# A change to a kernel

A Trainium2 kernel in raw Bass. Each change is traced through the code before it is run; then its result is given, and at the end why.

## The inputs

From the reference program:

~~~python
D_MODEL = 1024
BATCH = 1
SEQ = 1024
DEPTH = 2
N_MIXERS = 2
HEAD_DIM = 64
N_ATTN_HEADS = D_MODEL // (2 * HEAD_DIM)
ATTN_QK_DIM = 2 * N_ATTN_HEADS * HEAD_DIM
ATTN_V_DIM = N_ATTN_HEADS * 2 * HEAD_DIM
NA_HEADS = D_MODEL // HEAD_DIM
GRID_W = 64
NA_KH = 8
NA_KW = 16
D_FF = 2816
CONV_W = 3
Q_BLOCK = 128
LN_EPS = 1e-5
RMS_EPS = 1e-5
kernel_name = "hybrid_diffattn_natten_convffn_deepnorm"
_drawn_inputs = setup_inputs
def setup_inputs(seed: int = 0) -> dict:
    key = jax.random.key(seed)
    ks = jax.random.split(key, 20)
    n_a = (DEPTH + 1) // 2
    n_b = DEPTH // 2
    beta = (8.0 * DEPTH) ** -0.25
    sd = D_MODEL ** -0.5
    nrm = jax.random.normal
    x = nrm(ks[0], (BATCH, SEQ, D_MODEL), jnp.float32)
    attn_w_qk = nrm(ks[1], (n_a, D_MODEL, 2 * ATTN_QK_DIM), jnp.float32) * sd
    attn_w_v = nrm(ks[2], (n_a, D_MODEL, ATTN_V_DIM), jnp.float32) * (sd * beta)
    attn_w_qkv = jnp.concatenate([attn_w_qk, attn_w_v], axis=-1)
    attn_w_o = nrm(ks[3], (n_a, ATTN_V_DIM, D_MODEL), jnp.float32) * (ATTN_V_DIM ** -0.5 * beta)
    attn_lambda = nrm(ks[4], (n_a, 4, HEAD_DIM), jnp.float32) * 0.1
    attn_subln_g = 1.0 + 0.02 * nrm(ks[5], (n_a, 2 * HEAD_DIM), jnp.float32)
    na_dim = NA_HEADS * HEAD_DIM
    na_w_qk = nrm(ks[6], (n_b, D_MODEL, 2 * na_dim), jnp.float32) * sd
    na_w_v = nrm(ks[7], (n_b, D_MODEL, na_dim), jnp.float32) * (sd * beta)
    na_w_qkv = jnp.concatenate([na_w_qk, na_w_v], axis=-1)
    na_b_qkv = 0.01 * nrm(ks[8], (n_b, 3 * na_dim), jnp.float32)
    na_rpb = 0.05 * nrm(ks[9], (n_b, NA_HEADS, 2 * NA_KH - 1, 2 * NA_KW - 1), jnp.float32)
    na_w_o = nrm(ks[10], (n_b, na_dim, D_MODEL), jnp.float32) * (na_dim ** -0.5 * beta)
    na_b_o = 0.01 * nrm(ks[11], (n_b, D_MODEL), jnp.float32)
    ffn_w_in = nrm(ks[12], (DEPTH, D_MODEL, 2 * D_FF), jnp.float32) * (sd * beta)
    ffn_b_in = 0.01 * nrm(ks[13], (DEPTH, 2 * D_FF), jnp.float32)
    ffn_conv_w = nrm(ks[14], (DEPTH, CONV_W, 2 * D_FF), jnp.float32) * (CONV_W ** -0.5)
    ffn_conv_b = 0.01 * nrm(ks[15], (DEPTH, 2 * D_FF), jnp.float32)
    ffn_w_out = nrm(ks[16], (DEPTH, D_FF, D_MODEL), jnp.float32) * (D_FF ** -0.5 * beta)
    ffn_b_out = 0.01 * nrm(ks[17], (DEPTH, D_MODEL), jnp.float32)
    ln_g = 1.0 + 0.02 * nrm(ks[18], (DEPTH, 2, D_MODEL), jnp.float32)
    ln_b = 0.02 * nrm(ks[19], (DEPTH, 2, D_MODEL), jnp.float32)
    return {"x": x, "attn_w_qkv": attn_w_qkv, "attn_w_o": attn_w_o,
            "attn_lambda": attn_lambda, "attn_subln_g": attn_subln_g,
            "na_w_qkv": na_w_qkv, "na_b_qkv": na_b_qkv, "na_rpb": na_rpb,
            "na_w_o": na_w_o, "na_b_o": na_b_o,
            "ffn_w_in": ffn_w_in, "ffn_b_in": ffn_b_in, "ffn_conv_w": ffn_conv_w,
            "ffn_conv_b": ffn_conv_b, "ffn_w_out": ffn_w_out, "ffn_b_out": ffn_b_out,
            "ln_g": ln_g, "ln_b": ln_b}
def setup_inputs(seed=0):
    import zlib
    import numpy as np
    out = dict(_drawn_inputs(seed))
    spreads = {}
    factors = {'attn_lambda': 24.162,
     'attn_subln_g': 8.0,
     'na_b_qkv': 8.0,
     'na_rpb': 49.261,
     'na_b_o': 8.0,
     'ffn_b_in': 25.325,
     'ffn_conv_b': 26.348,
     'ffn_b_out': 5.55}
    for name, (base, spread) in spreads.items():
        noise = np.random.default_rng([zlib.crc32(name.encode()), seed]).standard_normal(out[name].shape)
        drawn = base * np.exp(spread * noise) if base else spread * noise
        out[name] = __import__('jax').numpy.asarray(drawn.astype(out[name].dtype))
    for name, factor in factors.items():
        out[name] = (out[name] * factor).astype(out[name].dtype)
    return out
~~~

## The kernel

This version passes the check below. Parts that the changes do not touch are left out, as marked.

~~~python
import math
from contextlib import ExitStack
import concourse.bass as bass
from concourse import mybir
F32 = mybir.dt.float32
F32R = mybir.dt.float32r
ALU = mybir.AluOpType
ACT = mybir.ActivationFunctionType
P = 128
BANK = 512
LEFT = 48
READY_HEADS = 2
# ... lines 13 to 15 left out
class Mem:
# ... lines 17 to 22 left out
    def sb(self, name, shape, dt=F32):
        return self.ctx.enter_context(self.nc.sbuf_tensor(f"{self.prefix}_{name}", shape, dt))
# ... lines 25 to 29 left out
    def ps(self, name, shape):
        return self.ctx.enter_context(self.nc.psum_tensor(f"{self.prefix}_{name}", shape, F32))
    def sem(self, name):
        self.sems.append(self.nc.alloc_semaphore(f"{self.prefix}_{name}"))
        return self.sems[-1]
def column_tile(w, start):
    return w.rearrange("(k p) n -> p k n", p=P)[:, :, bass.ds(start, P)]
class Prefetch:
    def __init__(self, m, wraw, tiles):
        self.wraw, self.tiles, self.done = wraw, tiles, m.sem("prefetched")
# ... lines 40 to 45 left out
    def wait(self, eng):
        eng.wait_ge(self.done, 16 * len(self.tiles))
class FirstHeads:
    def __init__(self, nc, m, raw, OT, XTh, XTl, tiles):
        self.nc, self.raw, self.OT, self.XTh, self.XTl, self.tiles = nc, raw, OT, XTh, XTl, tiles
# ... lines 51 to 61 left out
def diff_attention_stage(nc, x, w_qkv, lam_vec, subln_g, rpb, Z, OT, XTh, XTl, ident, S, lambda_init, shared_raw, next_tiles):
    D = w_qkv.shape[0]
    KT = D // P
# ... lines 65 to 80 left out
    with ExitStack() as ctx:
        m = Mem(nc, ctx, "da")
        wraw = shared_raw[:].rearrange("p s (k n) -> p s k n", k=KT)
        prefetch = Prefetch(m, shared_raw, next_tiles)
        wh = m.sb("wh", [P, 3, KT, P], F32R)
        wl = m.sb("wl", [P, 3, KT, P], F32R)
        raw = m.sb("raw", [P, 3, S])
# ... lines 88 to 129 left out
        w_high, w_low = m.sem("w_high"), m.sem("w_low")
# ... lines 131 to 154 left out
        def _(sp):
# ... lines 156 to 222 left out
        def _(pool):
# ... lines 224 to 297 left out
        def _(pe):
# ... lines 299 to 466 left out
        def _(act):
# ... lines 468 to 522 left out
            def ready_o(i, q):
                act.wait_ge(pv_done, i + 1)
                nc.scalar.activation(sq[:], pb[:, 0:QW], ACT.Square).then_inc(sq_ready, 1)
                nc.scalar.activation(og[:, q % 2], pb[:, 0:QW], ACT.Copy, scale=gsub[:, 1:2]).then_inc(og_ready, 1)
            def stacks(h, after):
# ... lines 528 to 530 left out
                for c in range(2):
                    a = slice(c * DH, (c + 1) * DH)
                    nc.scalar.activation(KH[a, c], raw[a, 1], ACT.Copy).then_inc(stack_high, 1)
                    nc.scalar.activation(QS[a, c], raw[a, 0], ACT.Copy).then_inc(stack_high, 1)
# ... lines 535 to 589 left out
        def _(dve):
            def x_low_part(t):
                dve.wait_ge(x_high, t + 1)
                at = (slice(None), slice(None), slice(t * P, (t + 1) * P))
                nc.vector.tensor_tensor(out=XTl[at], in0=xp[t], in1=XTh[at].bitcast(F32), op=ALU.subtract).then_inc(x_low, 1)
            def w_low_part(j):
                dve.wait_ge(w_high, j + 1)
                nc.vector.tensor_tensor(out=wl[:, j], in0=wraw[:, j % 2], in1=wh[:, j].bitcast(F32),
                                        op=ALU.subtract).then_inc(w_low, 1)
# ... lines 599 to 608 left out
            for i in range(2):
                nc.vector.tensor_tensor_reduce(out=lamp[:, i], in0=lamv[:, 2 * i * DH:(2 * i + 1) * DH],
                                               in1=lamv[:, (2 * i + 1) * DH:(2 * i + 2) * DH], scale=1.0, scalar=0.0,
                                               op0=ALU.mult, op1=ALU.add, accum_out=lams[:, i:i + 1]).then_inc(lam_dots, 1)
            nc.vector.tensor_scalar(gsub[:, 1:2], gsub[:, 0:1], 1.0 - lambda_init, None, ALU.mult).then_inc(g_ready, 1)
            def take_low(i, high, out):
                dve.wait_ge(t_high, i + 1)
                nc.vector.tensor_tensor(out=out, in0=tb[:], in1=high.bitcast(F32), op=ALU.subtract).then_inc(t_low, 1)
            def take_map(h, qt):
                at = (slice(None), (qt // 2) % 2, slice(None), slice((qt % 2) * P, (qt % 2 + 1) * P))
                take_low(t_index(h, qt), ATh[at], ATl[at])
            def combine(n, b):
                dve.wait_ge(scaled, n + 1)
                nc.vector.scalar_tensor_tensor(out=E[:, b, 0], in0=E[:, b, 0], scalar=rden[:, b, 0:1], in1=E[:, b, 1],
                                               op0=ALU.mult, op1=ALU.add).then_inc(combined, 1)
            def finish_o(h, q, out):
# ... lines 625 to 628 left out
                nc.vector.tensor_tensor(out=ostage[:, q % 2], in0=out[:, QW:2 * QW], in1=og[:, q % 2], op=ALU.mult).then_inc(o_ready, 1)
            def mean_square(i, out):
                dve.wait_ge(sum_done, i + 1)
                nc.vector.tensor_scalar(ms[:], out[:, QW:QW + 2], 1.0 / P, RMS_EPS, ALU.mult, ALU.add).then_inc(ms_ready, 1)
            def stacks(h):
                for c in range(2):
                    a, b = slice(c * DH, (c + 1) * DH), slice((1 - c) * DH, (2 - c) * DH)
                    dve.wait_ge(stack_high, 4 * h + 2 * c + 1)
                    nc.vector.tensor_tensor(out=KL[a, c], in0=raw[a, 1], in1=KH[a, c].bitcast(F32),
                                            op=ALU.subtract).then_inc(stack_low, 1)
                    dve.wait_ge(stack_high, 4 * h + 2 * c + 2)
                    nc.vector.tensor_tensor(out=QS[b, c], in0=raw[a, 0], in1=QS[a, c].bitcast(F32),
                                            op=ALU.subtract).then_inc(stack_low, 1)
# ... lines 642 to 654 left out
            def late_map(n):
                at = (slice(None), (n + QT) // 2 % 2, slice(None), slice((n % 2) * P, (n % 2 + 1) * P))
# ... lines 657 to 713 left out
            nc.vector.scalar_tensor_tensor(out=neglam[:], in0=lams[:, 3:4], scalar=-lambda_init, in1=lams[:, 2:3],
                                           op0=ALU.add, op1=ALU.subtract).then_inc(lam_ready, 1)
# ... lines 716 to 719 left out
class Norm:
    EPS = 1e-5
    def __init__(self, nc, m, X, g, b, XTh, XTl, ident, turned_psum, finished, gb=None):
        self.nc, self.X, self.g, self.b = nc, X, g, b
        self.XTh, self.XTl, self.ident, self.tp, self.finished = XTh, XTl, ident, turned_psum, finished
        TT, self.D = X.shape[1:]
        self.gb = m.sb("gb", [P, 2, self.D]) if gb is None else gb
        self.stats = m.sb("stats", [P, self.D // BANK, 6])
        self.mv = m.sb("mv", [P, TT, 2])
        self.ve = m.sb("ve", [P, TT])
        self.rstd = m.sb("rstd", [P, TT])
# ... lines 731 to 742 left out
        self.low_done = m.sem("low_done")
# ... lines 744 to 748 left out
    def load(self, sp):
        for i, v in enumerate((self.g, self.b)):
            sp.dma_start(self.gb[:, i], v.rearrange("(o d) -> o d", o=1).to_broadcast([P, self.D])).then_inc(self.gb_in, 16)
    def statistics(self, dve, t):
        nc = self.nc
        for i in range(self.D // BANK):
            nc.vector.bn_stats(self.stats[:, i], self.X[:, t, i * BANK:(i + 1) * BANK]).then_inc(self.stats_done, 1)
# ... lines 756 to 759 left out
    def gain(self, dve, t):
        if t == 0:
            dve.wait_ge(self.gb_in, 32)
        x = self.X[:, t]
        self.nc.vector.scalar_tensor_tensor(out=x, in0=x, scalar=self.mv[:, t, 0:1], in1=self.gb[:, 0], op0=ALU.subtract,
                                            op1=ALU.mult).then_inc(self.gained, 1)
    def finish(self, dve, t):
        dve.wait_ge(self.gained, t + 1)
        dve.wait_ge(self.rooted, t + 1)
        x = self.X[:, t]
        self.nc.vector.scalar_tensor_tensor(out=x, in0=x, scalar=self.rstd[:, t:t + 1], in1=self.gb[:, 1], op0=ALU.mult,
# ... lines 771 to 778 left out
    def scale(self, act, t):
        act.wait_ge(self.gained, t + 1)
        act.wait_ge(self.rooted, t + 1)
        self.nc.scalar.activation(self.X[:, t], self.X[:, t], ACT.Copy, scale=self.rstd[:, t:t + 1]).then_inc(self.scaled, 1)
    def shift(self, pool, t):
        pool.wait_ge(self.scaled, t + 1)
        self.nc.gpsimd.tensor_tensor(out=self.X[:, t], in0=self.X[:, t], in1=self.gb[:, 1], op=ALU.add).then_inc(self.shifted, 1)
    def turn(self, pe, t):
        self.wait_y(pe, t)
        if t >= 2:
            pe.wait_ge(self.low_done, t - 1)
        for k in range(self.D // P):
            last = self.nc.tensor.transpose(self.tp[t % 2][:, k], self.X[:, t, k * P:(k + 1) * P], self.ident[:])
        last.then_inc(self.turned, 1)
    def high(self, act, t):
        act.wait_ge(self.turned, t + 1)
        self.nc.scalar.activation(self.XTh[:, :, t * P:(t + 1) * P], self.tp[t % 2][:], ACT.Copy).then_inc(self.high_done, 1)
    def low(self, dve, t):
        dve.wait_ge(self.high_done, t + 1)
# ... lines 798 to 804 stand in the diff
        m = Mem(nc, ctx, name)
# ... lines 806 to 812 stand in the diff
        sums += [pg[t % 2][:] for t in range(FIRST, TT)]
        FINISHED = (TT - 2, TT - 1)
        norm = Norm(nc, m, X, g, b, XTh, XTl, ident, tp, FINISHED)
        w_in = [m.sem(f"w_in{i}") for i in range(2)]
        o_in = [m.sem(f"o_in{i}") for i in range(2)]
        x_in = [m.sem(f"x_in{t}") for t in range(TT)]
# ... lines 819 to 824 stand in the diff
        TURNS = {4: [0], 5: [1, 2], 6: [3, 4], 7: [5, 6, 7]}
        @block.sync
        def _(sp):
            def load_head(k):
                sp.dma_start(oraw[:, k % 2], OT[k * P:(k + 1) * P, :]).then_inc(o_in[k % 2], 16)
            for k in range(READY_HEADS, READY_HEADS + 2):
                load_head(k)
            for k in range(2, KT):
                if k == 2:
                    sp.wait_ge(first_low, 1)
                else:
                    sp.wait_ge(w_low, k - 2)
                sp.dma_start(raw[:, k % 2], w_o[k * P:(k + 1) * P, :]).then_inc(w_in[k % 2], 16)
# ... lines 838 to 840 left out
            for t in range(TT):
                sp.dma_start(X[:, t], x[t * P:(t + 1) * P, :]).then_inc(x_in[t], 16)
                if t == 0:
                    norm.load(sp)
            sp.wait_ge(w_low, KT - 1)
            prefetch.start(sp)
            prefetch.wait(sp)
        @block.gpsimd
        def _(pool):
            norm.set_power(pool)
            for k in range(1, KT):
                pool.wait_ge(w_high, k + 1)
                nc.gpsimd.tensor_tensor(out=wl[:, k], in0=raw[:, k % 2], in1=wh[:, k].bitcast(F32),
                                        op=ALU.subtract).then_inc(w_low, 1)
# ... lines 855 to 860 stand in the diff
                    biased(t)
            pool.wait_ge(norm.gb_in, 32)
            for t in range(TT):
                norm.root(pool, t)
                if b_o is not None and t == 0:
# ... lines 866 to 879 stand in the diff
                for n, (o, w) in enumerate(((XTh, wh), (XTh, wl), (XTl, wh))):
                    for half in range(D // BANK):
                        last = nc.tensor.matmul(sums[t][:, half * BANK:(half + 1) * BANK],
                                                o[:, k, t * P:(t + 1) * P], w[:, k, half * BANK:(half + 1) * BANK],
# ... lines 884 to 889 stand in the diff
                else:
                    pe.wait_ge(w_low, k)
                if k >= READY_HEADS:
                    pe.wait_ge(o_low, k - READY_HEADS + 1)
                for t in range(FIRST):
                    products(t, k)
            for t in range(FIRST, TT):
                pe.wait_ge(summed, t - FIRST + 1 if t < FIRST + 2 else t - 1)
                for k in range(KT):
                    products(t, k)
# ... lines 900 to 906 stand in the diff
                act.dma_start(bias[:], b_o.rearrange("(o d) -> o d", o=1).to_broadcast([P, D])).then_inc(bias_in, 16)
            for k in range(KT):
                if k >= 2:
                    act.wait_ge(w_in[k % 2], 16 * (k // 2))
                nc.scalar.activation(wh[:, k], raw[:, k % 2], ACT.Copy).then_inc(w_high, 1)
                if k < READY_HEADS:
                    continue
                act.wait_ge(o_in[k % 2], 16 * ((k - READY_HEADS) // 2 + 1))
                nc.scalar.activation(XTh[:, k], oraw[:, k % 2], ACT.Copy).then_inc(o_high, 1)
            for t in range(3):
                norm.scale(act, t)
            for t in range(FIRST, TT):
                for u in NORMS[t]:
# ... lines 920 to 925 stand in the diff
            dve.wait_ge(w_high, 1)
            nc.vector.tensor_tensor(out=wl[:, 0], in0=raw[:, 0], in1=wh[:, 0].bitcast(F32), op=ALU.subtract).then_inc(first_low, 1)
            for k in range(READY_HEADS, KT):
                dve.wait_ge(o_high, k - READY_HEADS + 1)
                nc.vector.tensor_tensor(out=XTl[:, k], in0=oraw[:, k % 2], in1=XTh[:, k].bitcast(F32),
                                        op=ALU.subtract).then_inc(o_low, 1)
            def add(t):
                dve.wait_ge(product, t + 1)
                dve.wait_ge(x_in[t], 16)
                nc.vector.scalar_tensor_tensor(out=X[:, t], in0=X[:, t], scalar=alpha, in1=sums[t], op0=ALU.mult,
                                               op1=ALU.add).then_inc(summed, 1)
            def normed(t):
                dve.wait_ge(summed, t + 1)
                if b_o is not None:
                    if t >= FIRST:
                        if t == FIRST:
                            dve.wait_ge(bias_in, 16)
                        nc.vector.tensor_tensor(out=X[:, t], in0=X[:, t], in1=bias[:], op=ALU.add).then_inc(with_bias, 1)
                    dve.wait_ge(with_bias, t + 1)
                norm.statistics(dve, t)
                norm.gain(dve, t)
                if t in FINISHED:
                    norm.finish(dve, t)
            for t in range(FIRST):
                add(t)
            for t in range(3):
                normed(t)
            add(4), normed(3), norm.low(dve, 0)
            add(5), normed(4), norm.low(dve, 1), norm.low(dve, 2), normed(5)
            add(6), normed(6), norm.low(dve, 3), norm.low(dve, 4)
            add(7), normed(7)
# ... lines 957 to 963 stand in the diff
    HK = KT // 2
    S = TT * P
    NT = 2 * FT
    PLAIN = 1
    NS = FT - PLAIN
    GROUPS = FT // 2 - 2
    OUTS = TT * (D // BANK)
    LAST = GROUPS * OUTS
    SLOTS = 4
# ... lines 973 to 975 left out
    with ExitStack() as ctx:
        m = Mem(nc, ctx, name)
        prefetch = None if last_layer else Prefetch(m, wraw, next_tiles)
        Rh = m.sb("Rh", [P, SLOTS, BANK], F32R)
        Rl, Rf = m.sb_two_names("Rl", [P, SLOTS, BANK])
        WDh, WDhf = m.sb_two_names("WDh", [P, 2, D])
        WDl, WDf = m.sb_two_names("WDl", [P, 2, D])
        H = m.sb("H", [P, 2, S + 2])
        C = m.sb("C", [P, 2, S])
        part = m.sb("part", [P, 2, BANK])
        par = m.sb("par", [P, 5, NT])
        centre = m.sb("centre", [P, 2, NT])
        delta = m.sb("delta", [P, 2, FT])
        plus = m.sb("plus", [P, P], F32R)
# ... lines 990 to 998 stand in the diff
        norm = Norm(nc, m, X, g, b, XTh, XTl, ident, ph, FINISHED, gain_rows)
        piece_in = [m.sem(f"piece_in{i}") for i in range(4)]
        quad_sum, quad_high, quad_low = m.sem("quad_sum"), m.sem("quad_high"), m.sem("quad_low")
        down_in = [m.sem(f"down_in{i}") for i in range(2)]
        down_high, down_low = m.sem("down_high"), m.sem("down_low")
        par_in, par_turned, par_set, pads_set, bias_in = (m.sem(s) for s in ("par_in", "par_turned", "par_set", "pads_set", "bias_in"))
        centre_step = m.sem("centre_step")
        plus_set, tokens_mixed, mixed, mix_high, mix_low = (
            m.sem(s) for s in ("plus_set", "tokens_mixed", "mixed", "mix_high", "mix_low"))
        up_done, up_out = m.sem("up_done"), m.sem("up_out")
# ... lines 1009 to 1015 left out
        block = ctx.enter_context(nc.Block())
        EARLY = 8
        POOL_BIAS = 6
        def a_slot(f):
            return (WH[:, 6 + f % 2], WL[:, 6 + f % 2]) if f < FT - 2 else (WH[:, f - FT + 4], WL[:, f - FT + 4])
        def d_slot(f):
            if f < FT - 2:
                return WDh[:, f % 2], WDl[:, f % 2], WDf[:, f % 2]
            return WH[:, f - FT + 2], WL[:, f - FT + 2], wraw[:, f - FT + 2]
        def block_of(x, k, t):
            return x[:, (k - 1) * HK:k * HK, (t - 1) * BANK:t * BANK]
# ... lines 1027 to 1030 left out
        def quad(gate, k):
            return wraw[:, gate, (k - 1) * BANK:k * BANK]
        quarter = {(k, t): (block_of(XTh, k, t), block_of(XTl, k, t)) for k in (1, 2) for t in (1, 2)}
        places = {B1: (kept_block(WH, 2), kept_block(WL, 2)), B3: (kept_block(WH, 4), kept_block(WL, 4)),
                  B4: (kept_block(WH, 0), kept_block(WL, 0)), B7: quarter[2, 1], B6: quarter[1, 2]}
        def four(x):
            return x.rearrange("p a (h n) -> p a h n", h=2)
        def tokens(k, t):
            return X[:, (t - 1) * 4:t * 4, (k - 1) * BANK:k * BANK].rearrange("p (a h) n -> p a h n", h=2)
        in_c, in_h, in_d = four(C[:]), four(H[:, :, 1:S + 1]), four(WDhf[:])
        token_mixes = {B1: (tokens(1, 1), tokens(2, 2), ALU.add, in_c), B3: (tokens(1, 2), tokens(2, 2), ALU.subtract, in_h),
                       B4: (tokens(2, 1), tokens(1, 1), ALU.subtract, in_c), B7: (tokens(2, 1), tokens(2, 2), ALU.add, in_d)}
# ... lines 1043 to 1047 left out
        def _(sp):
            sp.dma_start(prow[:, 0], b_in.rearrange("(t p) -> t p", p=P)).then_inc(par_in, 16)
            sp.dma_start(prow[:, 1:4], conv_w.rearrange("c (t p) -> t c p", p=P)).then_inc(par_in, 16)
            sp.dma_start(prow[:, 4], conv_b.rearrange("(t p) -> t p", p=P)).then_inc(par_in, 16)
# ... lines 1052 to 1066 left out
            def down(f):
                if f == 0:
                    sp.wait_ge(par_turned, 1)
                elif f == 1:
                    sp.wait_ge(biased, TT)
# ... lines 1072 to 1078 left out
            sp.dma_start(bias, b_out.rearrange("(o d) -> o d", o=1).to_broadcast([P, D])).then_inc(bias_in, 16)
# ... lines 1080 to 1090 left out
            norm.load(sp)
            if prefetch:
                sp.wait_ge(down_low, FT)
                prefetch.start(sp)
                prefetch.wait(sp)
            for t in range(TT):
                norm.wait_y(sp, t)
                sp.dma_start(x_out[t * P:(t + 1) * P, :], X[:, t]).then_inc(y_stored[t % 2], 16)
            for i in range(2):
                sp.wait_ge(y_stored[i], 16 * (TT // 2))
        @block.gpsimd
        def _(pool):
            nc.gpsimd.memset(H[:, :, 0:1], 0.0).then_inc(pads_set, 1)
            nc.gpsimd.memset(H[:, :, S + 1:S + 2], 0.0).then_inc(pads_set, 1)
            def add_bias(t):
# ... lines 1106 to 1108 left out
                nc.gpsimd.tensor_tensor(out=X[:, t], in0=X[:, t], in1=bias, op=ALU.add).then_inc(biased, 1)
            def quad_add(f, j):
                n, i = f - PLAIN, index(f, j)
                a, b, op = {M5: ((0, 1), (0, 2), ALU.add), M2: ((1, 1), (1, 2), ALU.add), M1: ((0, 1), (1, 2), ALU.add),
                            M7: ((0, 2), (1, 2), ALU.subtract), M6: ((1, 1), (0, 1), ALU.subtract)}[j]
# ... lines 1114 to 1118 left out
            def quad_lower(f, j):
# ... lines 1120 to 1122 left out
                nc.gpsimd.tensor_tensor(out=Rl[:, i % SLOTS], in0=src, in1=Rh[:, i % SLOTS].bitcast(F32),
                                        op=ALU.subtract).then_inc(quad_low, 1)
            def down_lower(f):
                pool.wait_ge(down_high, f + 1)
                high, low, full = d_slot(f)
                nc.gpsimd.tensor_tensor(out=low, in0=full, in1=high.bitcast(F32),
                                        op=ALU.subtract).then_inc(down_low, 1)
# ... lines 1130 to 1150 left out
                    next_quads(f + 1)
            for f in range(FT - 3, FT):
                down_lower(f)
            norm.set_power(pool)
            pool.wait_ge(norm.gb_in, 32)
            for t in range(TT):
                norm.root(pool, t)
                if t:
# ... lines 1159 to 1174 stand in the diff
                for half in range(2):
                    n = 2 * c + half
                    if n >= 2:
                        pe.wait_ge(mix_low, n - 1)
                    for k in range(2 * half, 2 * half + 2):
                        for t in range(4):
                            last = nc.tensor.transpose(po[:, k, t * P:(t + 1) * P], sums[:, t // 2, t % 2, k * P:(k + 1) * P],
                                                       ident[:])
                    last.then_inc(mixed, 1)
            def sum_mix(c):
                (ah, al), (bh, bl) = quarter[1, 2], quarter[1, 1]
                pe.wait_ge(plus_set, 1)
                for half in range(2):
                    n = 2 * c + half
                    pe.wait_ge(mix_low, n - 1)
                    for i in range(2 * half, 2 * half + 2):
                        for j, x in enumerate((ah, al, bh, bl)):
                            last = nc.tensor.matmul(po[:, i], plus[:], x[:, i], start=(j == 0), stop=(j == 3))
                    last.then_inc(mixed, 1)
            def multiply(f, j, out):
# ... lines 1195 to 1197 left out
                for k in range(HK):
                    wh, wl = (part[:, i % SLOTS, k * P:(k + 1) * P] for part in (Rh, Rl))
                    for n, (w, x) in enumerate(((wh, xh), (wh, xl), (wl, xh))):
# ... lines 1201 to 1238 left out
            def products(out, r, f0, n, first, last_f):
                t, half = r // 2, r % 2
                for f in range(f0, f0 + n):
                    (ah, al), (wh, wl, _) = a_slot(f), d_slot(f)
                    for j, (a, w) in enumerate(((ah, wh), (ah, wl), (al, wh))):
                        last = nc.tensor.matmul(out, a[:, t * P:(t + 1) * P], w[:, half * BANK:(half + 1) * BANK],
# ... lines 1245 to 1255 left out
            def down_four():
# ... lines 1257 to 1276 left out
                    products(last_bank(r), r, f0 + 3, 1, f0, FT - 1).then_inc(down_done, 1)
                for r in range(EARLY, OUTS):
                    pe.wait_ge(added, LAST + r - 3 if r >= EARLY + 4 else LAST + r - 7)
                    products(last_bank(r), r, f0, 4, f0, FT - 1).then_inc(down_done, 1)
                    if r % 2 and not last_layer:
                        u = r // 2 - 4
                        if u < 2:
                            pe.wait_ge(added, LAST + 2 * u + 6)
                        norm.turn(pe, u)
# ... lines 1286 to 1302 stand in the diff
                if f % 2 == 0 and f < FT - 2:
                    down(f // 2 - 1)
            down_four()
        @block.scalar
        def _(act):
            nc.scalar.preload_act_table(ACT.Gelu)
            def take(a):
                f, parity = a // 2, a % 2
                idx = f + parity * FT
                act.wait_ge(up_done, a + 1)
                if f:
                    act.wait_ge(conv_done, a - 1)
                nc.scalar.activation(H[:, parity, 1:S + 1], flat[parity], ACT.Identity, bias=par[:, 0, idx:idx + 1])
                if parity == 0 and f:
                    act.wait_ge(a_low, f)
                nc.scalar.activation(C[:, parity], flat[parity], ACT.Identity, bias=centre[:, 1, idx:idx + 1],
                                     scale=par[:, 2, idx:idx + 1]).then_inc(up_out, 1)
# ... lines 1320 to 1322 left out
            def high(f):
# ... lines 1324 to 1328 left out
                nc.scalar.activation(a_slot(f)[0], C[:, 0], ACT.Copy).then_inc(a_high, 1)
            def mix_copy(c):
                for half in range(2):
                    act.wait_ge(mixed, 2 * c + half + 1)
                    at = slice(2 * half, 2 * half + 2)
                    nc.scalar.activation(places[c][0][:, at], po[:, at], ACT.Copy).then_inc(mix_high, 1)
            def down_copy(f):
                act.wait_ge(down_in[f % 2], 16 * (f // 2 + 1))
                high_, _, full = d_slot(f)
                if f >= FT - 2:
                    act.wait_ge(made, index(FT - 1, M4) + 1)
                nc.scalar.activation(high_, full, ACT.Copy).then_inc(down_high, 1)
            def quad_copy(f, j):
# ... lines 1342 to 1351 left out
                nc.scalar.activation(Rh[:, i % SLOTS], src, ACT.Copy).then_inc(quad_high, 1)
            def keep(f, j):
                n = f - PLAIN
                act.wait_ge(made, index(f, j) + 1)
                if j == M5:
                    if n:
                        act.wait_ge(cross_h, 2 * n)
                    nc.scalar.activation(part[:, 0], P12, ACT.Copy).then_inc(kept, 1)
                else:
                    nc.scalar.activation(part[:, 1], P21, ACT.Copy).then_inc(kept, 1)
            def centre_tap(f, parity):
                n, idx = f - PLAIN, f + parity * FT
                act.wait_ge(a_low, f)
                act.wait_ge(cross_h, 2 * n + 1 + parity)
                act.wait_ge(main_h, 2 * n + 1 + parity)
                nc.scalar.activation(C[:, parity], H[:, parity, 1:S + 1], ACT.Identity, bias=par[:, 4, idx:idx + 1],
                                     scale=par[:, 2, idx:idx + 1]).then_inc(tapped, 1)
            nc.scalar.activation(plus[:], ident[:], ACT.Copy).then_inc(plus_set, 1)
# ... lines 1370 to 1376 stand in the diff
            mix_copy(B3)
            act.wait_ge(tokens_mixed, 4)
            for t in range(4):
                nc.scalar.activation(X[:, t], X[:, t], ACT.Copy, scale=alpha).then_inc(rescaled, 1)
            mix_copy(B4)
            act.wait_ge(par_set, 1)
            act.wait_ge(pads_set, 2)
            act.wait_ge(centre_step, 2)
            take(0)
            for t in range(4, TT):
                nc.scalar.activation(X[:, t], X[:, t], ACT.Copy, scale=alpha).then_inc(rescaled, 1)
# ... lines 1388 to 1427 left out
            for t in range(TT):
                if t >= 4 and not last_layer:
                    norm.high(act, t - 4)
                if t not in FINISHED:
                    norm.scale(act, t)
            if not last_layer:
                for t in range(TT - 4, TT):
                    norm.high(act, t)
        @block.vector
        def _(dve):
            def mix_lower(c):
                for half in range(2):
                    dve.wait_ge(mix_high, 2 * c + half + 1)
                    at = slice(2 * half, 2 * half + 2)
                    high, low = places[c]
                    nc.vector.tensor_tensor(out=low[:, at], in0=po[:, at], in1=high[:, at].bitcast(F32),
                                            op=ALU.subtract).then_inc(mix_low, 1)
            def add(r):
                t, half = r // 2 % TT, r % 2
                at = X[:, t, half * BANK:(half + 1) * BANK]
                dve.wait_ge(down_done, r + 1)
                nc.vector.tensor_tensor(out=at, in0=po[:, r % 4], in1=at, op=ALU.add).then_inc(added, 1)
            def left(f, parity):
# ... lines 1451 to 1455 left out
                nc.vector.scalar_tensor_tensor(out=C[:, parity], in0=H[:, parity, 0:S], scalar=par[:, 1, idx:idx + 1],
                                               in1=C[:, parity], op0=ALU.mult, op1=ALU.add).then_inc(conv_link, 1)
            def right(f, parity):
                a, idx = 2 * f + parity, f + parity * FT
                dve.wait_ge(conv_link, a + 1)
                nc.vector.scalar_tensor_tensor(out=C[:, parity], in0=H[:, parity, 2:S + 2], scalar=par[:, 3, idx:idx + 1],
                                               in1=C[:, parity], op0=ALU.mult, op1=ALU.add).then_inc(conv_done, 1)
            def product(f):
                dve.wait_ge(gated, f + 1)
                nc.vector.tensor_tensor(out=C[:, 0], in0=C[:, 0], in1=C[:, 1], op=ALU.mult).then_inc(prod_ready, 1)
            def low(f):
                dve.wait_ge(a_high, f + 1)
                high, out = a_slot(f)
                nc.vector.tensor_tensor(out=out, in0=C[:, 0], in1=high.bitcast(F32), op=ALU.subtract).then_inc(a_low, 1)
            def sum_u(f):
# ... lines 1471 to 1480 left out
                nc.vector.tensor_tensor(out=U, in0=P11, in1=part[:, 0], op=ALU.subtract).then_inc(u_first, 1)
                dve.wait_ge(kept, 2 * n + 2)
                dve.wait_ge(u_first, n + 1)
                nc.vector.tensor_tensor(out=U, in0=U, in1=part[:, 1], op=ALU.subtract).then_inc(u_done, 1)
# ... lines 1485 to 1506 left out
            def add_bias(t):
                dve.wait_ge(rescaled, t + 1)
                dve.wait_ge(bias_in, 16)
                nc.vector.tensor_tensor(out=X[:, t], in0=X[:, t], in1=bias, op=ALU.add).then_inc(biased, 1)
# ... lines 1511 to 1520 left out
            dve.wait_ge(par_set, 1)
            nc.vector.tensor_tensor(out=centre[:, 0], in0=par[:, 0], in1=par[:, 2], op=ALU.mult).then_inc(centre_step, 1)
            dve.wait_ge(centre_step, 1)
            nc.vector.tensor_tensor(out=centre[:, 1], in0=centre[:, 0], in1=par[:, 4], op=ALU.add).then_inc(centre_step, 1)
            for i in range(2):
                nc.vector.tensor_tensor(out=delta[:, i], in0=par[:, 0, i * FT:(i + 1) * FT],
                                        in1=par[:, 0, (1 - i) * FT:(2 - i) * FT], op=ALU.subtract).then_inc(centre_step, 1)
            mix_lower(B3)
            mix_lower(B4)
            for f in range(PLAIN, FT):
# ... lines 1531 to 1555 left out
                if f % 2 == 0 and f < FT - 2:
                    done = OUTS * (f // 2 - 1)
                    left(f, 0)
                    if f == 2:
                        dve.wait_ge(biased, TT)
# ... lines 1561 to 1574 left out
            def add_last(r):
                t, half = r // 2, r % 2
                at = X[:, t, half * BANK:(half + 1) * BANK]
                dve.wait_ge(down_done, LAST + r + 1)
                nc.vector.tensor_tensor(out=at, in0=last_bank(r), in1=at, op=ALU.add).then_inc(added, 1)
# ... lines 1580 to 1592 left out
def neighbourhood_stage(nc, w_qkv, b_qkv, Z, OT, XTh, XTl, ident, S, GW, KH_, KW, shared_raw, next_tiles):
    D = w_qkv.shape[0]
    KT = D // P
# ... lines 1596 to 1603 left out
    WIDE = KH_ * GW
    KB = WIDE // P
# ... lines 1606 to 1613 left out
    with ExitStack() as ctx:
        m = Mem(nc, ctx, "na")
        wraw = shared_raw[:].rearrange("p s (k n) -> p s k n", k=KT)
        prefetch = Prefetch(m, shared_raw, next_tiles)
        wh = m.sb("wh", [P, 3, KT, P], F32R)
        wl = m.sb("wl", [P, 3, KT, P], F32R)
        raw = m.sb("raw", [P, 3, S])
# ... lines 1621 to 1644 left out
        w_high, w_low = m.sem("w_high"), m.sem("w_low")
# ... lines 1646 to 1672 left out
        def _(sp):
# ... lines 1674 to 1721 left out
        def _(pool):
# ... lines 1723 to 1731 left out
            def table(h, c):
# ... lines 1733 to 1739 left out
                for r in range(2):
                    at = slice(r * GW, (r + 1) * GW)
# ... lines 1742 to 1763 left out
            def cross_v(h, s):
                pool.wait_ge(t_low, v_index(h, 1) + 1)
                pool.wait_ge(scaled, STEPS * h + s + 1)
                for r in range(2):
                    at, tile = slice(r * GW, (r + 1) * GW), KB * (1 - r)
# ... lines 1769 to 1814 left out
        def _(pe):
            def project(h, j, i0, n):
                if i0 == 0:
                    if j % 2 == 0:
                        pe.wait_ge(w_low, 3 * h + j // 2 + 1)
# ... lines 1820 to 1832 left out
            def score(h, s):
# ... lines 1834 to 1849 left out
                if wraps[qt]:
                    for r in range(2):
                        q = QZ[:, c, qt - WRAP0, r]
                        at = lo + r * WIDE
# ... lines 1854 to 1864 left out
            def turn_v(h, part):
# ... lines 1866 to 1869 left out
                for k in range(KB):
                    at = (part * KB + k) * P
                    last = nc.tensor.transpose(tb[i % 2][:, k, :], raw[:, 2, at:at + P], ident[:])
                last.then_inc(turned, 1)
            def weigh(h, s):
# ... lines 1875 to 1891 left out
                if wraps[qt]:
                    for r, v in enumerate((V[:, v0, c], Vx[:, qt - WRAP0, c])):
                        at = slice(r * GW, (r + 1) * GW)
# ... lines 1895 to 1899 left out
            nc.tensor.transpose(pb[1][:, 0:3 * H], brow[:], ident[0:3 * H, 0:3 * H]).then_inc(b_turned, 1)
# ... lines 1901 to 1926 left out
        def _(act):
            nc.scalar.preload_act_table(ACT.Exp)
            for j in range(3):
                if j == 2:
                    act.wait_ge(w_in[0], 16)
                nc.scalar.activation(wh[:, j], wraw[:, j % 2], ACT.Copy).then_inc(w_high, 1)
            act.wait_ge(b_turned, 1)
            nc.scalar.activation(bq[:].rearrange("p j h -> p (j h)"), pb[1][:, 0:3 * H], ACT.Copy).then_inc(b_set, 1)
            act.wait_ge(b_set, 1)
            nc.scalar.activation(bq[:, 0], bq[:, 0], ACT.Copy, scale=-(DH ** -0.5)).then_inc(b_scaled, 1)
# ... lines 1937 to 1942 left out
            def high(h, s):
# ... lines 1944 to 1947 left out
                nc.scalar.activation(PT[:, step % 3, :, 0], tb[i % 2][:], ACT.Copy).then_inc(t_high, 1)
            def high_v(h, part):
# ... lines 1950 to 1953 left out
                nc.scalar.activation(V[:, part * KB:(part + 1) * KB, :, 0],
                                     tb[i % 2][:].rearrange("p k (c d) -> p k c d", c=2), ACT.Copy).then_inc(t_high, 1)
            def take_o(h, s):
# ... lines 1957 to 1960 left out
                nc.scalar.activation(otmp[:], pb[pair % 2][DH:P, :], ACT.Copy).then_inc(o_half, 1)
            def stacks(h, c):
                a, _ = halves(c)
# ... lines 1964 to 1967 left out
                nc.scalar.activation(KH[a, c], raw[a, 1], ACT.Copy).then_inc(stack_high[c], 1)
                nc.scalar.activation(QS[a, c], raw[a, 0], ACT.Copy).then_inc(stack_high[c], 1)
# ... lines 1970 to 2011 left out
        def _(dve):
            def low(h, s):
                step, i = STEPS * h + s, t_index(h, s)
                dve.wait_ge(t_high, i + 1)
                nc.vector.tensor_tensor(out=PT[:, step % 3, :, 1], in0=tb[i % 2][:],
                                        in1=PT[:, step % 3, :, 0].bitcast(F32), op=ALU.subtract).then_inc(t_low, 1)
            def low_v(h, part):
                i, at = v_index(h, part), slice(part * KB, (part + 1) * KB)
                dve.wait_ge(t_high, i + 1)
                nc.vector.tensor_tensor(out=V[:, at, :, 1], in0=tb[i % 2][:].rearrange("p k (c d) -> p k c d", c=2),
                                        in1=V[:, at, :, 0].bitcast(F32), op=ALU.subtract).then_inc(t_low, 1)
            def add_o(h, s):
# ... lines 2024 to 2033 left out
                at = (s // 2 % 2) * 2 * P
                nc.vector.tensor_tensor(out=ostage[:, (s // 4) % 2, at:at + 2 * P].rearrange("p (t q) -> p t q", t=2),
                                        in0=osum[:, :, 0], in1=osum[:, :, 1], op=ALU.add).then_inc(o_ready, 1)
            def stacks(h, c):
                a, b = halves(c)
                dve.wait_ge(stack_high[c], 2 * h + 2)
                nc.vector.tensor_tensor(out=QS[b, c], in0=raw[a, 0], in1=QS[a, c].bitcast(F32),
                                        op=ALU.subtract).then_inc(stack_low[c], 1)
                nc.vector.tensor_tensor(out=KL[a, c], in0=raw[a, 1], in1=KH[a, c].bitcast(F32),
                                        op=ALU.subtract).then_inc(stack_low[c], 1)
                dve.wait_ge(stack_low[c], 2 * h + 2)
                nc.vector.tensor_copy(KL[b, c], KL[a, c].bitcast(F32)).then_inc(kl_dup[c], 1)
            for j in range(3):
                dve.wait_ge(w_high, j + 1)
                nc.vector.tensor_tensor(out=wl[:, j], in0=wraw[:, j % 2], in1=wh[:, j].bitcast(F32),
                                        op=ALU.subtract).then_inc(w_low, 1)
# ... lines 2050 to 2081 left out
def build(nc, x, attn_w_qkv, attn_w_o, attn_lambda, attn_subln_g, na_w_qkv, na_b_qkv, na_rpb, na_w_o, na_b_o,
          ffn_w_in, ffn_b_in, ffn_conv_w, ffn_conv_b, ffn_w_out, ffn_b_out, ln_g, ln_b, out):
    _, S, D = x.shape
    GW, KROWS, KCOLS = 64, 8, 16
    depth = ffn_w_in.shape[0]
    alpha = (2.0 * depth) ** 0.25
    lambda_init = 0.8 - 0.6
    x_dram, out_dram = x[0], out[0]
    OT = nc.dram_tensor("heads_t", [D, S], F32, kind="Internal").ap()
    x1 = nc.dram_tensor("x_mid", [S, D], F32, kind="Internal").ap()
    Z = nc.dram_tensor("rpb_rows", [na_rpb.shape[1], na_rpb.shape[2], GW * P], F32, kind="Internal").ap()
    with ExitStack() as ctx:
        XTh = ctx.enter_context(nc.sbuf_tensor("XTh", [P, D // P, S], F32R))
        XTl = ctx.enter_context(nc.sbuf_tensor("XTl", [P, D // P, S], F32R))
        raw = ctx.enter_context(nc.sbuf_tensor("raw_weights", [P, 2, D], F32))
        ident = ctx.enter_context(nc.sbuf_tensor("ident", [P, P], F32))
        first_rows = [[w[0][k * P:(k + 1) * P, :] for k in range(2)] for w in (attn_w_o, na_w_o)]
        first_up = [[column_tile(w, gate * ffn_w_out.shape[1]) for gate in range(2)] for w in (ffn_w_in[0], ffn_w_in[1])]
        first_qk = [column_tile(na_w_qkv[0], j * D) for j in range(2)]
        diff_attention_stage(nc, x_dram, attn_w_qkv[0], attn_lambda[0], attn_subln_g[0], na_rpb[0], Z, OT, XTh, XTl,
                             ident, S, lambda_init, raw, first_rows[0])
        for i in range(depth):
            if i == 1:
                neighbourhood_stage(nc, na_w_qkv[0], na_b_qkv[0], Z, OT, XTh, XTl, ident, S, GW, KROWS, KCOLS, raw,
                                    first_rows[1])
            with ExitStack() as layer:
                X = layer.enter_context(nc.sbuf_tensor(f"X{i}", [P, S // P, D], F32))
# ... lines 2109 to 2119 stand in the diff
    import numpy as np
    import concourse.bacc as bacc
    from concourse.bass_utils import run_bass_kernel_spmd
    nc = bacc.Bacc("TRN2", target_bir_lowering=False, num_devices=1, dynamic_dma_scratch_size=512)
    arrays, args = {}, []
    for name in _INS:
        a = np.ascontiguousarray(inputs[name])
        arrays[f"in_{name}"] = a
# ... lines 2128 to 2132 left out
~~~

## The check

Each version is built for the chip and then run in the instruction-level simulator with its race detector on. The run must end, and the outputs must be finite and agree with the reference within bounds. A version can fail by a data race, a semaphore race, a deadlock, NaN or inf, wrong values, a read of memory that it has not written, or a refusal by the build. The simulator fills memory that was never written with NaN and refuses most reads of bytes that still belong to an earlier tile.

## Change 1, to the kernel above

~~~diff
--- before.py
+++ after.py
@@ -798,7 +798,7 @@
         at = (slice(None), slice(None), slice(t * P, (t + 1) * P))
         self.nc.vector.tensor_tensor(out=self.XTl[at], in0=self.tp[t % 2][:], in1=self.XTh[at].bitcast(F32),
                                      op=ALU.subtract).then_inc(self.low_done, 1)
-def output_stage(nc, name, OT, w_o, b_o, x, g, b, X, XTh, XTl, ident, alpha, raw, wh, wl, next_tiles):
+def output_stage(nc, name, OT, w_o, b_o, x, g, b, X, XTh, XTl, ident, alpha, raw, wh, wl, next_tiles, acc):
     S, D = x.shape
     KT, TT = D // P, S // P
     with ExitStack() as ctx:
@@ -806,7 +806,8 @@
         prefetch = Prefetch(m, raw, next_tiles)
         oraw = m.sb("oraw", [P, 2, S])
         bias = m.sb("bias", [P, D])
-        pg = [m.ps(f"pg{i}", [P, D]) for i in range(2)]
+        up_high, up_low = m.sb("up_high", [P, 2, D], F32R), m.sb("up_low", [P, 2, D], F32R)
+        pg = acc
         tp = [m.ps(f"tp{i}", [P, KT, P]) for i in range(2)]
         FIRST = 4
         sums = [pg[0][:], pg[1][:], tp[0][:].rearrange("p k n -> p (k n)"), tp[1][:].rearrange("p k n -> p (k n)")]
@@ -819,6 +820,7 @@
         bias_in = m.sem("bias_in")
         first_low = m.sem("first_low")
         w_high, w_low, o_high, o_low = m.sem("w_high"), m.sem("w_low"), m.sem("o_high"), m.sem("o_low")
+        up_rounded, up_split, up_copied = m.sem("up_rounded"), m.sem("up_split"), m.sem("up_copied")
         product, summed, with_bias = (m.sem(s) for s in ("product", "summed", "with_bias"))
         block = ctx.enter_context(nc.Block())
         NORMS = {4: [3], 5: [4], 6: [5, 6], 7: [7]}
@@ -855,6 +857,13 @@
             def biased(t):
                 pool.wait_ge(summed, t + 1)
                 nc.gpsimd.tensor_tensor(out=X[:, t], in0=X[:, t], in1=bias[:], op=ALU.add).then_inc(with_bias, 1)
+            def split_up():
+                prefetch.wait(pool)
+                for k in range(2):
+                    nc.gpsimd.tensor_scalar(up_high[:, k], raw[:, k], 1.0, 1.0, ALU.mult, ALU.mult).then_inc(up_rounded, 1)
+                    pool.wait_ge(up_rounded, k + 1)
+                    nc.gpsimd.tensor_tensor(out=up_low[:, k], in0=raw[:, k], in1=up_high[:, k].bitcast(F32),
+                                            op=ALU.subtract).then_inc(up_split, 1)
             if b_o is not None:
                 pool.wait_ge(bias_in, 16)
                 for t in range(FIRST - 1):
@@ -866,14 +875,12 @@
                     biased(FIRST - 1)
                 if t not in FINISHED:
                     norm.shift(pool, t)
+                if t == TT - 2:
+                    split_up()
             pool.wait_ge(product, TT)
-            prefetch.wait(pool)
             for k in range(2):
-                at = KT - 2 + k
-                nc.gpsimd.tensor_scalar(wh[:, at], raw[:, k], 1.0, 1.0, ALU.mult, ALU.mult).then_inc(w_high, 1)
-                pool.wait_ge(w_high, KT + k + 1)
-                nc.gpsimd.tensor_tensor(out=wl[:, at], in0=raw[:, k], in1=wh[:, at].bitcast(F32),
-                                        op=ALU.subtract).then_inc(w_low, 1)
+                nc.gpsimd.tensor_scalar(wl[:, KT - 2 + k], up_low[:, k].bitcast(F32), 1.0, 1.0, ALU.mult,
+                                        ALU.mult).then_inc(up_copied, 1)
         @block.tensor
         def _(pe):
             def products(t, k):
@@ -884,6 +891,13 @@
                                                 start=(k == 0 and n == 0), stop=(k == KT - 1 and n == 2))
                 if k == KT - 1:
                     last.then_inc(product, 1)
+            def up_half(a):
+                pe.wait_ge(up_split, a + 1)
+                pe.wait_ge(summed, TT - 1 + a)
+                for k in range(KT):
+                    for n, (w, x) in enumerate(((up_high, XTh), (up_high, XTl), (up_low, XTh))):
+                        nc.tensor.matmul(acc[a][:, 0:BANK], w[:, a, k * P:(k + 1) * P], x[:, k, 0:BANK],
+                                         start=(k == 0 and n == 0), stop=(k == KT - 1 and n == 2))
             for k in range(KT):
                 if k == 0:
                     pe.wait_ge(first_low, 1)
@@ -900,7 +914,11 @@
                 for u in TURNS[t]:
                     if u < 2:
                         pe.wait_ge(summed, u + 3)
+                    if u == TT - 1:
+                        pe.wait_ge(norm.low_done, TT // 2)
+                        up_half(0)
                     norm.turn(pe, u)
+            up_half(1)
         @block.scalar
         def _(act):
             if b_o is not None:
@@ -920,6 +938,11 @@
                     if u not in FINISHED:
                         norm.scale(act, u)
                 for u in TURNS[t]:
+                    if u == TT - 1:
+                        act.wait_ge(product, TT)
+                        act.wait_ge(up_rounded, 2)
+                        for k in range(2):
+                            nc.scalar.activation(wh[:, KT - 2 + k], up_high[:, k].bitcast(F32), ACT.Copy).then_inc(up_copied, 1)
                     norm.high(act, u)
         @block.vector
         def _(dve):
@@ -957,7 +980,7 @@
             for t in range(5, TT):
                 norm.low(dve, t)
 def ffn_stage(nc, name, w_in_d, b_in, conv_w, conv_b, w_out, b_out, g, b, x_out, X, XTh, XTl, ident, alpha, last_layer,
-              wraw, WH, WL, WHf, next_tiles):
+              wraw, WH, WL, WHf, next_tiles, acc):
     D = w_in_d.shape[0]
     FF = w_out.shape[0]
     KT, TT, FT = D // P, X.shape[1], FF // P
@@ -990,9 +1013,9 @@
         prow = WDf[0:NT, 0, 0:5 * P].rearrange("p (c n) -> p c n", c=5)
         bias = WDf[:, 1]
         gain_rows = WHf[:, 4:6]
-        ph = [m.ps(f"ph{i}", [P, KT, P]) for i in range(2)]
+        ph = [a[:].rearrange("p (k n) -> p k n", n=P) for a in acc]
         po = m.ps("po", [P, 4, BANK])
-        flat = [ph[i][:].rearrange("p k n -> p (k n)") for i in range(2)]
+        flat = [a[:] for a in acc]
         P11, P12, P21, P22 = (flat[i][:, h * BANK:(h + 1) * BANK] for i in range(2) for h in range(2))
         U = po[:, 3]
         FINISHED = (TT - 1,)
@@ -1159,16 +1182,15 @@
                     norm.shift(pool, t - 1)
         @block.tensor
         def _(pe):
-            def up_plain(a, half):
-                if a and half == 0:
+            def up_plain(a):
+                at = slice(BANK, 2 * BANK)
+                if a:
                     pe.wait_ge(par_set, 1)
-                at = slice(half * BANK, (half + 1) * BANK)
                 for k in range(KT):
                     for n, (w, x) in enumerate(((WH, XTh), (WH, XTl), (WL, XTh))):
                         last = nc.tensor.matmul(flat[a][:, at], w[:, 6 + a, k * P:(k + 1) * P], x[:, k, at],
                                                 start=(k == 0 and n == 0), stop=(k == KT - 1 and n == 2))
-                if half:
-                    last.then_inc(up_done, 1)
+                last.then_inc(up_done, 1)
             def turn_mix(c):
                 pe.wait_ge(tokens_mixed, c + 1)
                 sums = token_mixes[c][3]
@@ -1286,17 +1308,15 @@
                         if r == OUTS - 1:
                             for u in range(TT - 4, TT):
                                 norm.turn(pe, u)
-            up_plain(0, 0)
             pe.wait_ge(par_in, 48)
             for c in range(5):
-                last = nc.tensor.transpose(flat[1][:, c * NT:(c + 1) * NT], prow[:, c], ident[0:NT, 0:NT])
+                last = nc.tensor.transpose(flat[1][:, BANK + c * NT:BANK + (c + 1) * NT], prow[:, c], ident[0:NT, 0:NT])
             last.then_inc(par_turned, 1)
             turn_mix(B1)
-            up_plain(0, 1)
+            up_plain(0)
             turn_mix(B3)
-            up_plain(1, 0)
+            up_plain(1)
             turn_mix(B4)
-            up_plain(1, 1)
             turn_mix(B7)
             for f in range(PLAIN, FT):
                 up_seven(f)
@@ -1370,7 +1390,7 @@
             quad_copy(PLAIN, M5)
             quad_copy(PLAIN, M2)
             act.wait_ge(par_turned, 1)
-            nc.scalar.activation(par[:].rearrange("p c n -> p (c n)"), flat[1][:, 0:5 * NT], ACT.Copy).then_inc(par_set, 1)
+            nc.scalar.activation(par[:].rearrange("p c n -> p (c n)"), flat[1][:, BANK:BANK + 5 * NT], ACT.Copy).then_inc(par_set, 1)
             mix_copy(B1)
             quad_copy(PLAIN, M1)
             quad_copy(PLAIN, M3)
@@ -2109,11 +2129,12 @@
                 WH = layer.enter_context(nc.sbuf_tensor(f"WH{i}", [P, D // P, D], F32R))
                 WHf = nc.alloc_sbuf_tensor_at(f"WHf{i}", [P, D // P, D], F32, offset=nc.sbuf_base - 4 * D // P * D)
                 WL = layer.enter_context(nc.sbuf_tensor(f"WL{i}", [P, D // P, D], F32R))
+                acc = [layer.enter_context(nc.psum_tensor(f"acc{i}_{j}", [P, D], F32)) for j in range(2)]
                 output_stage(nc, f"wo{i}", OT, (attn_w_o, na_w_o)[i][0], (None, na_b_o[0])[i], (x_dram, x1)[i],
-                             ln_g[i, 0], ln_b[i, 0], X, XTh, XTl, ident, alpha, raw, WH, WL, first_up[i])
+                             ln_g[i, 0], ln_b[i, 0], X, XTh, XTl, ident, alpha, raw, WH, WL, first_up[i], acc)
                 ffn_stage(nc, f"ff{i}", ffn_w_in[i], ffn_b_in[i], ffn_conv_w[i], ffn_conv_b[i], ffn_w_out[i], ffn_b_out[i],
                           ln_g[i, 1], ln_b[i, 1], (x1, out_dram)[i], X, XTh, XTl, ident, alpha, i == depth - 1, raw, WH,
-                          WL, WHf, first_qk)
+                          WL, WHf, first_qk, acc)
 _INS = ["x", "attn_w_qkv", "attn_w_o", "attn_lambda", "attn_subln_g", "na_w_qkv", "na_b_qkv", "na_rpb", "na_w_o",
         "na_b_o", "ffn_w_in", "ffn_b_in", "ffn_conv_w", "ffn_conv_b", "ffn_w_out", "ffn_b_out", "ln_g", "ln_b"]
 def kernel(**inputs):
~~~

### Trace

1. Hunks in order.
 - `output_stage` takes `acc`; `pg = acc`, and `up_high`, `up_low` ([P,2,1024] F32R) are new in SBUF.
 - Semaphores `up_rounded`, `up_split`, `up_copied` are new.
 - Pool gains `split_up()`, called at t == 6. Its tail now copies only `up_low` into `wl[:, 6..7]`.
 - PE gains `up_half(a)`: `up_half(0)` runs before `turn(7)`, `up_half(1)` runs last.
 - ACT copies `up_high` into `wh[:, 6..7]` before `high(7)`.
 - `ffn_stage` takes `acc`; `ph` and `flat` are views of it. `up_plain` does only tokens 512:1024.
 - The parameter transposes and the `par` read move to bank 1 of `flat[1]`.
 - `build` allocates two PSUM tensors `acc` per layer.

2. PSUM space. Each `acc` is 4096 bytes, 2 banks, so 4 in all. `tp` adds 2 x 2 banks in `output_stage`, making 8 of 8. In the FFN, `acc` 4 plus `po` 4 makes 8, since the old `ph` allocations are gone. It fits.

3. SBUF space in bytes per partition.
 - `XTh` + `XTl` 65536, `raw` 8192, `ident` 512, X 32768, WH + WL 65536: 172544.
 - `oraw` 8192, `bias` 4096, `up_high` + `up_low` 16384: 201216.
 - `gb` 8192, `stats` 48, `mv` 64, `ve` 32, `rstd` 32: 209584, plus a small hidden power tile.
 - The Trainium skill gives about 208 KiB (212992) usable once 16 KiB of descriptor scratch is reserved, and this build asks for only 512 bytes of scratch. About 3.3 KiB remain even under the tighter figure.

4. Who fills the operands of `up_half`? `prefetch` writes `first_up` column tiles into `raw[:, 0..1]`, after SP's `sp.wait_ge(w_low, KT - 1)`. `w_low` still gets 7 increments from k = 1..7, and 7 is the value waited for. `split_up` runs `prefetch.wait(pool)`, rounds into `up_high[:, k]`, waits `up_rounded` k+1, then writes `up_low[:, k]` and increments `up_split`. PE waits `up_split` a+1. `raw[:, k]` is [p, 8 x 128], so the slice `k*P:(k+1)*P` is the stationary tile that `up_plain` used.

5. Are token columns 0:512 of `XTh`/`XTl` final at `up_half(0)`? `pe.wait_ge(norm.low_done, TT // 2)` is 4. DVE issues `low` 0, 1, 2, 3 in order, each after `high_done` t+1, so four increments cover high and low parts of tokens 0..3. Later `high`/`low` of 4..7 write columns 512 and up. Ordered.

6. Is `acc[0]` free? `sums[4..7]` are pg0, pg1, pg0, pg1. `up_half(0)` waits `summed` 7, so `add(6)`, the last reader of pg0, is done. `up_half(1)` waits `summed` 8, covering `add(7)`. While `up_half(0)` writes `acc[0]`, `add(7)` may read `acc[1]`, which is in other banks. No collision.

7. Can the new waits form a cycle? PE at t = 7: products(7), turn 5, turn 6, then `low_done` 4, `up_split` 1, `summed` 7.
 - `low(3)` needs `high(3)`, issued by ACT at loop t = 6 after `scale(5)`, and `turn(3)`, issued after products(6).
 - DVE reaches `low(3)` after `normed(6)`, whose `finish` needs `rooted` 7, which is Pool's `root(6)`, placed before `split_up`.
 - `split_up` needs only the prefetch. `root(7)` follows it; `finish(7)` needs `rooted` 8, and `turn(7)` follows through `wait_y`.
 - `turn(7)` needs `low_done` 6, i.e. `low(5)`; ACT issued `high(5)` before its new waits.
 - ACT waits `product` 8 (products(7), already issued before the turns) and `up_rounded` 2 (Pool). Neither needs `high(7)`.
 The chain ends.

8. Overwriting `wh`/`wl` slots 6 and 7: ACT waits `product` TT and Pool waits `product` TT, so all eight token products have read them. `up_half` reads `up_high`/`up_low`, not `wh`. ACT's read of `up_high` is behind `up_rounded` 2.

9. Pool's tail: `tensor_scalar(wl[:, KT - 2 + k], up_low[:, k]...)` reads what Pool wrote, with no `pool.wait_ge(up_split, ...)`. Is it ordered? The only printed wait in between is `product` TT, which PE posts before it waits for `up_split`, so that gives nothing. `up_low[:, 0]` precedes the instruction whose `up_rounded` 2 is then awaited. For `up_low[:, 1]`, `norm.root(pool, 7)` stands between, and its lines are left out; it may or may not wait on a Pool increment of its own. The Trainium skill says a Pool instruction needs a wait when it reads partitions that a different core wrote; here each core rereads its own 16 partitions, which it serves in turn. The code does place a wait between such a pair in `split_up`. This stays the weakest place and is not settled by the printed lines.

10. FFN start. Transposes write `flat[1]` columns 512..731 (NT 44, 220 columns), one bank, so bank 0 with the `up_half(1)` sums is untouched; the Trainium skill says a clear covers only the bank containing the output. ACT reads columns `BANK:BANK + 5 * NT`, a match. `up_plain(1)` waits `par_set` before overwriting bank 1. `up_plain(0)` writes bank 1 of `flat[0]`.

11. Removed pieces: `up_plain(1, 1)` after `turn_mix(B4)`. `up_done` still counts 1 and 2. Does `up_done` 2 now arriving before `turn_mix(B4)` free a buffer too soon? ACT's `mix_copy(B4)` waits on `mixed` before `take(0)`, so H and C writes stay behind the B4 transposes. B7 writes `quarter[2, 1]` only after PE's `mixed`, posted after both `up_plain` calls. `high(0)` overwrites WH slot 6 after `up_plain(0)`.

12. Numbers: bank 0 is built from tokens 0..511 and bank 1 from 512..1023, with the same three products and `start`/`stop` on each bank. `take` reads both halves. `wh`, `wl` recopy values that are already rounded. The end of the block separates the stages, as it already did for the unawaited last `w_low` writes that the FFN's PE read.

13. Weighing: waits, banks, space and values close. The riskiest new access is Pool's reread of `up_low[:, 1]`, resting on same-core order and the hidden `root(7)`; for the PE side the closing lines are `pe.wait_ge(norm.low_done, TT // 2)` and `pe.wait_ge(summed, TT - 1 + a)`. The forecast is a pass, with a data race as the main alternative.

Verdict before the run: it passes the check (chance of passing: 66 in 100).

### Result

The version failed with a data race.

~~~text
RaceCondition: Single-core race (core 0)
READ(wo0_up_low) without proper synchronization with prior op WRITE(wo0_up_low) which is Pool instruction #263, but this READ is only synchronized with Pool instructions through #262.
Prior Instruction I-3251 :  PL TensorTensor wait:S[wo0_up_rounded]>=2 out=[dt.float32r@wo0_up_low_set+1024:[[2048, 128], [1, 1024]]] in=[dt.float32@raw_weights_set+1024:[[2048, 128], [1, 1024]], dt.float32@wo0_up_high_set+1024:[[2048, 128], [1, 1024]]] op=AluOpType.subtract  update:S[wo0_up_split]++1
Current Instruction I-3256 :  PL TensorScalarPtr out=[dt.float32r@WL0_set+7168:[[8192, 128], [1, 1024]]] in=[dt.float32@wo0_up_low_set+1024:[[2048, 128], [1, 1024]], 1, 1] op0=AluOpType.mult reverse0=False op1=AluOpType.mult reverse1=False apply_transpose=False is_tensor_scalar_addr=False is_scalar_tensor_tensor=False is_tensor_tensor_scan=False negate_second_output=False  update:S[wo0_up_copied]++1
~~~

## Trying a fix

Step 9 names this reread. The message's WRITE is Pool #263, the second `up_low` subtract, `up_split` increment 2; READ I-3256 is the k = 1 copy into WL0, synchronized only through #262. The repair must wait for both `up_split` increments before the tail copies.

~~~diff
--- before.py
+++ after.py
@@ -879,4 +879,5 @@
                     split_up()
             pool.wait_ge(product, TT)
+            pool.wait_ge(up_split, 2)
             for k in range(2):
                 nc.gpsimd.tensor_scalar(wl[:, KT - 2 + k], up_low[:, k].bitcast(F32), 1.0, 1.0, ALU.mult,
~~~

Count 2 is reached only when both subtracts into `up_low` have completed, so both copies read finished data. Pool issued those subtracts earlier and they need nothing from its tail, so the new wait closes no cycle; it uses no space and changes no value. The remaining risk is a second fault hidden behind this one, chiefly in the later feed-forward block, where the bank split and the reordered mixes have not yet been run. Chance of passing: 86 in 100.

The patched version passed the check.

The run confirms that `pool.wait_ge(up_split, 2)` clears the race and that the feed-forward block then passes; the patched version was not run on a chip. It is a real order, so the fault is cured, and the change stays whole. "must wait for both `up_split` increments before the tail copies" is too strong: the k = 0 copy was already ordered, and only k = 1 needed the wait.

## Why change 1 failed

The race detector does not take program order on Pool as ordering a reread: the message shows a later Pool instruction racing with an earlier one. Before the change Pool never reread `wl`, and its reread of `wh` stood behind `pool.wait_ge(w_high, KT + k + 1)`.

Chip harm is unclear (not run): both operands start at partition 0 on 128 partitions, so each core rereads its own bytes, while the hazard that step 9 cites concerns a different core.

The trace in hindsight. Step 9 reached the exact pair and left it open: "each core rereads its own 16 partitions, which it serves in turn" was weighed as a possible ordering, and the hidden `root(7)` was left as a possible rescue. The check was never said to grant same-core order. Printed code showed the opposite habit, as step 9 itself noted for `split_up`: `pool.wait_ge(up_rounded, k + 1)` stands between Pool's own write and reread of `up_high`, over the same partitions, and `act.wait_ge(b_set, 1)` does the same on ACT.

Step 9's account of `up_low[:, 0]` and of `product` was right. Step 13 then ranked this place only as a risk and forecast a pass, although the printed lines left it open. Its opening claim that "waits, banks, space and values close" was false for the waits, and it went against step 9's own "not settled by the printed lines".

The recounted totals hold: 209584 bytes, 8 banks, columns 512 to 731, `low_done` 4, `summed` 7 and 8. The run of the patched version showed no second fault.

When a change makes Pool reread a buffer that Pool itself wrote, find an explicit drain between the two or a wait that covers the last such write, on its own increment, on that of a later Pool compute instruction, as for `up_low[:, 0]`, or on one that another engine posts after awaiting that write; a wait on an earlier Pool instruction, or on a PE increment posted without awaiting that write, does not satisfy the race detector.
